# A change to a kernel

A Trainium2 kernel in Tile. Each change is traced through the code before it is run; then its result is given, and at the end why.

## The reference

~~~python
import math
import jax, jax.numpy as jnp
from jax import lax
import numpy as np
D_MODEL = 2048
BATCH = 1
SEQ = 1024
DEPTH = 1
PLE_DIM = 256
ATTN_WIDTH = D_MODEL // 2
POOL_WIDTH = D_MODEL - ATTN_WIDTH
HEAD_DIM = 64
N_HEADS = ATTN_WIDTH // HEAD_DIM
N_KV_HEADS = max(1, N_HEADS // 8)
KV_GROUP = N_HEADS // N_KV_HEADS
WINDOW = 128
BLOCK = WINDOW
POOL_WINDOWS = (2, 4, 8, 16)
N_POOL_GROUPS = len(POOL_WINDOWS)
POOL_GROUP_DIM = POOL_WIDTH // N_POOL_GROUPS
REL_BUCKETS = 32
REL_MAX_DIST = 128
LN_EPS = 1e-5
DEEPNORM_ALPHA = (2.0 * DEPTH) ** 0.25
DEEPNORM_BETA = (8.0 * DEPTH) ** -0.25
Q_COLS = N_HEADS * HEAD_DIM
KV_COLS = N_KV_HEADS * HEAD_DIM
SPLIT_SIZES = (Q_COLS, KV_COLS, KV_COLS, ATTN_WIDTH, POOL_WIDTH, POOL_WIDTH)
SPLIT_POINTS = tuple(int(c) for c in np.cumsum(SPLIT_SIZES)[:-1])
IN_COLS = int(sum(SPLIT_SIZES))
kernel_name = "hymba_swa_sink_pool_deepnorm"
def t5_causal_bucket(dist):
    max_exact = REL_BUCKETS // 2
    d = jnp.maximum(dist, 0)
    d_f = jnp.maximum(d, 1).astype(jnp.float32)
    large = max_exact + (jnp.log(d_f / max_exact) / math.log(REL_MAX_DIST / max_exact)
                         * (REL_BUCKETS - max_exact)).astype(jnp.int32)
    large = jnp.minimum(large, REL_BUCKETS - 1)
    return jnp.where(d < max_exact, d, large)
def band_geometry():
    qq = jnp.arange(BLOCK)[:, None]
    kk = jnp.arange(2 * BLOCK)[None, :]
    dist = qq + BLOCK - kk
    in_window = (dist >= 0) & (dist < WINDOW)
    return dist, in_window
def layer_norm(x, gain, bias):
    xf = x.astype(jnp.float32)
    mu = jnp.mean(xf, axis=-1, keepdims=True)
    var = jnp.mean(jnp.square(xf - mu), axis=-1, keepdims=True)
    y = (xf - mu) * lax.rsqrt(var + LN_EPS)
    return (y * gain.astype(jnp.float32) + bias.astype(jnp.float32)).astype(x.dtype)
def banded_sink_attention(q, k, v, sinks, bias_hqk, valid):
    B, S, _ = q.shape
    nblk = S // BLOCK
    qb = q.reshape(B, nblk, BLOCK, N_KV_HEADS, KV_GROUP, HEAD_DIM)
    pad = ((0, 0), (BLOCK, 0), (0, 0))
    kp = jnp.pad(k, pad).reshape(B, nblk + 1, BLOCK, N_KV_HEADS, HEAD_DIM)
    vp = jnp.pad(v, pad).reshape(B, nblk + 1, BLOCK, N_KV_HEADS, HEAD_DIM)
    kb = jnp.concatenate([kp[:, :-1], kp[:, 1:]], axis=2)
    vb = jnp.concatenate([vp[:, :-1], vp[:, 1:]], axis=2)
    scale = 1.0 / math.sqrt(HEAD_DIM)
    scores = jnp.einsum('bnqhgd,bnkhd->bnhgqk', qb, kb).astype(jnp.float32) * scale
    scores = scores + bias_hqk[None, None]
    scores = jnp.where(valid[None, :, None, None], scores, -1e30)
    s_sink = sinks.astype(jnp.float32).reshape(N_KV_HEADS, KV_GROUP)[None, None, :, :, None, None]
    m = jnp.maximum(jnp.max(scores, axis=-1, keepdims=True), s_sink)
    e = jnp.exp(scores - m)
    denom = jnp.sum(e, axis=-1, keepdims=True) + jnp.exp(s_sink - m)
    probs = (e / denom).astype(v.dtype)
    out = jnp.einsum('bnhgqk,bnkhd->bnqhgd', probs, vb)
    return out.reshape(B, S, N_HEADS * HEAD_DIM)
def multiscale_pool(u, w_pool, pool_scale):
    B, S, _ = u.shape
    ug = u.reshape(B, S, N_POOL_GROUPS, POOL_GROUP_DIM).astype(jnp.float32)
    cs = jnp.cumsum(ug, axis=1)
    t = jnp.arange(S)
    means = []
    for g, w in enumerate(POOL_WINDOWS):
        c = cs[:, :, g]
        lagged = jnp.pad(c[:, :S - w], ((0, 0), (w, 0), (0, 0)))
        count = jnp.minimum(t + 1, w).astype(jnp.float32)[None, :, None]
        means.append((c - lagged) / count)
    pooled = jnp.stack(means, axis=2)
    diff = (pooled - ug).astype(u.dtype)
    mixed = jnp.einsum('bsgc,gcd->bsgd', diff, w_pool)
    return mixed.reshape(B, S, POOL_WIDTH) * pool_scale
def hybrid_layer(x, p_i, w_in, b_in, w_out, sinks, w_pool, pool_scale, w_ple, w_gate_ple,
                 ln_gain, ln_bias, bias_hqk, valid):
    h = jnp.einsum('bsd,dc->bsc', x, w_in) + b_in
    q, k, v, g_attn, u_pool, g_pool = jnp.split(h, SPLIT_POINTS, axis=-1)
    a = banded_sink_attention(q, k, v, sinks, bias_hqk, valid) * jax.nn.silu(g_attn)
    b = multiscale_pool(u_pool, w_pool, pool_scale) * jax.nn.silu(g_pool)
    mix = jnp.einsum('bsc,cd->bsd', jnp.concatenate([a, b], axis=-1), w_out)
    ple = jax.nn.sigmoid(jnp.einsum('bsd,de->bse', x, w_gate_ple)) * jnp.einsum('bsp,pd->bsd', p_i, w_ple)
    return layer_norm(DEEPNORM_ALPHA * x + mix + ple, ln_gain, ln_bias)
def setup_inputs(seed: int = 0) -> dict:
    key = jax.random.key(seed)
    ks = jax.random.split(key, 14)
    f32 = jnp.float32
    x = jax.random.normal(ks[0], (BATCH, SEQ, D_MODEL), f32)
    p = jax.random.normal(ks[1], (DEPTH, BATCH, SEQ, PLE_DIM), f32)
    w_in = jax.random.normal(ks[2], (DEPTH, D_MODEL, IN_COLS), f32) * D_MODEL ** -0.5
    b_in = jax.random.normal(ks[3], (DEPTH, IN_COLS), f32) * 0.02
    w_out = jax.random.normal(ks[4], (DEPTH, D_MODEL, D_MODEL), f32) * (D_MODEL ** -0.5 * DEEPNORM_BETA)
    attn_sinks = jax.random.normal(ks[5], (DEPTH, N_HEADS), f32) * 0.5
    rel_bias = jax.random.normal(ks[6], (REL_BUCKETS, N_HEADS), f32) * 0.1
    w_pool = jax.random.normal(ks[7], (DEPTH, N_POOL_GROUPS, POOL_GROUP_DIM, POOL_GROUP_DIM), f32) * POOL_GROUP_DIM ** -0.5
    pool_scale = 1.0 + 0.1 * jax.random.normal(ks[8], (DEPTH, POOL_WIDTH), f32)
    w_ple = jax.random.normal(ks[9], (DEPTH, PLE_DIM, D_MODEL), f32) * PLE_DIM ** -0.5
    w_gate_ple = jax.random.normal(ks[10], (DEPTH, D_MODEL, D_MODEL), f32) * D_MODEL ** -0.5
    ln_gain = 1.0 + 0.02 * jax.random.normal(ks[11], (DEPTH, D_MODEL), f32)
    ln_bias = 0.02 * jax.random.normal(ks[12], (DEPTH, D_MODEL), f32)
    return {"x": x, "p": p, "w_in": w_in, "b_in": b_in, "w_out": w_out,
            "attn_sinks": attn_sinks, "rel_bias": rel_bias, "w_pool": w_pool,
            "pool_scale": pool_scale, "w_ple": w_ple, "w_gate_ple": w_gate_ple,
            "ln_gain": ln_gain, "ln_bias": ln_bias}
def reference(x, p, w_in, b_in, w_out, attn_sinks, rel_bias, w_pool, pool_scale, w_ple,
              w_gate_ple, ln_gain, ln_bias):
    S = x.shape[1]
    nblk = S // BLOCK
    dist, in_window = band_geometry()
    bias_hqk = jnp.transpose(rel_bias[t5_causal_bucket(dist)], (2, 0, 1)).astype(jnp.float32)
    bias_hqk = bias_hqk.reshape(N_KV_HEADS, KV_GROUP, BLOCK, 2 * BLOCK)
    k_pos = (jnp.arange(nblk) * BLOCK - BLOCK)[:, None, None] + jnp.arange(2 * BLOCK)[None, None, :]
    valid = in_window[None] & (k_pos >= 0)
    for i in range(DEPTH):
        x = hybrid_layer(x, p[i], w_in[i], b_in[i], w_out[i], attn_sinks[i], w_pool[i],
                         pool_scale[i], w_ple[i], w_gate_ple[i], ln_gain[i], ln_bias[i],
                         bias_hqk, valid)
    return x
_drawn_inputs = setup_inputs
def setup_inputs(seed=0):
    import zlib
    import numpy as np
    out = dict(_drawn_inputs(seed))
    spreads = {}
    factors = {'b_in': 8.0,
     'attn_sinks': 61.315,
     'rel_bias': 26.333,
     'pool_scale': 3.58,
     'ln_gain': 8.44,
     'ln_bias': 8.442}
    for name, (base, spread) in spreads.items():
        noise = np.random.default_rng([zlib.crc32(name.encode()), seed]).standard_normal(out[name].shape)
        drawn = base * np.exp(spread * noise) if base else spread * noise
        out[name] = __import__('jax').numpy.asarray(drawn.astype(out[name].dtype))
    for name, factor in factors.items():
        out[name] = (out[name] * factor).astype(out[name].dtype)
    return out
~~~

## The kernel

This version passes the check below. Parts that the changes do not touch are left out, as marked.

~~~python
from contextlib import ExitStack
import numpy as np
import concourse.bass as bass
import concourse.tile as tile
from concourse import mybir
from concourse.masks import make_identity
F32 = mybir.dt.float32
F32R = mybir.dt.float32r
AF = mybir.ActivationFunctionType
ALU = mybir.AluOpType
PSUM = bass.MemoryType.PSUM
DRAM = bass.MemoryType.DRAM
P = 128
T = 512
H = 4 * P
D = 2048
NB = 16
ALPHA = 2.0 ** 0.25
EPS = 1e-5
NEG = -1e30
Q0, KB, VB, GA0, U0, GP0 = 0, 8, 9, 10, 18, 26
C_BIN, C_PS, C_G, C_B, C_SINK, C_HEAD, C_N = 0, 34, 42, 58, 74, 138, 202
UNITS = {"p1": "b11", "p2": "b21", "p6": "t2", "p5": "t1", "p7": "t3", "p3": "b22", "p4": "t4"}
ALONE = ("p1", "p2", "p6", "p5", "p7", "p3", "p4")
BESIDE = ("p1", "p2", "p5", "p6", "p7", "p3", "p4")
PLAIN = ("a11", "a12", "a21", "a22")
BANKS = ("qa", "qb"), ("qa", "qb"), ("sc", "sc")
F1, F2 = 768, 256
RAWS = 5
EARLY = (0, 1, 6, 7)
POOL_MIX = {3: 13, 2: 14, 1: 13}
class Job:
    def __init__(self, w, b0, b1, half, first, done, tokens=2 * T, plain=False, ahead=None):
        self.ahead, self.filled, self.mean, self.apart, self.wait = ahead, False, False, False, 4
        self.w, self.b, self.half, self.first, self.done = w, (b0, b1), half, first, done
        self.tokens, self.plain = tokens, plain
class Layer:
    def __init__(self, ctx, tc, x, p, win, wgate, wout, wple, wpool, cst, rel, out):
# ... lines 39 to 43 left out
        self.ps = self.pool("ps", 1, space=PSUM)
# ... lines 45 to 55 left out
        self.cst = self.fix.tile([P, C_N], F32, name="cst")
# ... lines 57 to 63 left out
    def pool(self, n, b, ctx=None, **k):
        return (ctx or self.ctx).enter_context(self.tc.tile_pool(name=n, bufs=b, **k))
    def work_pool(self, n, b, ctx):
        return self.pool(n, b, ctx, side="right", reuse_waits="tile")
    def name(self, s):
        self.n += 1
        return f"{s}_{self.n}"
    def tile(self, pool, shape, tag, dt=F32, **k):
        return pool.tile(list(shape), dt, name=self.name(tag), tag=tag, **k)
    def slot(self, dt=F32):
        return self.tile(self.slots, [P, self.slot_n], "s", dt)
    def extra(self, dt=F32):
        return self.tile(self.extras, [P, T], "e", dt)
    def bank(self, tag, bufs, shape=(P, T)):
        return self.tile(self.ps, shape, tag, bufs=bufs)
    def scratch(self, s):
        n = self.name(s)
        return self.dram.tile([P, 2 * T], F32, name=n, tag=n)
    def c(self, i, n=1):
        return self.cst[:, i : i + n]
    def tt(self, out, a, b, op, eng=None):
        return (eng or self.nc.vector).tensor_tensor(out=out, in0=a, in1=b, op=op)
    def ident_act(self, out, a, bias=0.0, scale=1.0):
        self.nc.scalar.activation(out, a, AF.Identity, bias=bias, scale=scale)
    def lo(self, out, a, hi):
        return self.tt(out, a, hi.bitcast(F32), ALU.subtract)
    def mark(self, engine, ins):
        self.latest[engine] = ins.ins
        return ins
    def load(self, out, src):
        self.nc.sync.dma_start(out=out, in_=src)
        return out
    def aside(self, out, src):
        self.nc.gpsimd.dma_start(out=out, in_=src)
    def fetch(self, src, extra=False):
        s = self.extra() if extra else self.slot()
        return self.load(s[:, : src.shape[-1]], src)
    def split(self, src, extra=False):
        n = src.shape[-1]
        hi, lo = ((self.extra if extra else self.slot)(F32R)[:, :n] for _ in range(2))
        self.nc.scalar.copy(out=hi, in_=src)
        self.lo(lo, src, hi)
        return hi, lo
    def after(self, n, fn):
        self.todo.setdefault(self.clock + n, []).append(fn)
    def tick(self):
        self.clock += 1
        for fn in self.todo.pop(self.clock, []):
            fn()
    def later(self, n, fn):
        def run():
            with ExitStack() as ctx:
                for ins in self.latest.values():
                    ctx.enter_context(self.tc.issue_after(ins))
                fn()
        self.after(n, run)
    def drain(self):
        while self.todo:
            self.tick()
    def mm3(self, ps, w, x, start, stop):
        (wh, wl), (xh, xl) = w, x
        mm = self.nc.tensor.matmul
        mm(ps, wh, xh, start=start, stop=False, skip_group_check=True)
        mm(ps, wh, xl, start=False, stop=False, skip_group_check=True)
        return mm(ps, wl, xh, start=False, stop=stop, skip_group_check=True)
    def add(self, *jobs):
        order = PLAIN if jobs[0].plain else ALONE if len(jobs) == 1 else BESIDE
        self.groups.append((jobs, order))
        self.seq += [(j, o) for o in order for j in jobs]
    def feed_raw(self, until=None):
        while self.to_feed:
            job, i = self.to_feed[0]
            if self.ring[-RAWS] not in self.freed and (until is None or (until, 1) in self.ring):
                return
            self.to_feed.pop(0)
            t = self.tile(self.rp, [P, 2 * H], "raw")
            self.raw.setdefault(job, []).append(t)
            self.load(t, job.w[job.b[i], job.half])
            self.ring.append((job, i))
    def three_sums(self, job):
        r0, r1 = self.raw[job]
        a11, a21, a22 = r0[:, :H], r1[:, :H], r1[:, H:]
        s1 = self.s1[job] = self.tile(self.sp, [P, H], "s1")
        self.tt(s1, a21, a22, ALU.add)
        self.tt(a21, a11, a21, ALU.subtract)
        self.tt(a11, s1, a11, ALU.subtract)
    def make_unit(self, i):
# ... lines 151 to 167 left out
        hi, lo = self.tile(self.wp, [P, H], "wh", F32R), self.tile(self.wp, [P, H], "wl", F32R)
# ... lines 169 to 176 left out
    def units_to(self, n):
        while self.n_split < min(n, len(self.seq)):
            self.make_unit(self.n_split)
            self.n_split += 1
    def take(self):
        i = self.n_used
        self.n_used += 1
        self.units_to(i + 4)
        return self.unit.pop(i)
    def split_unit(self, u, src):
        hi, lo = self.x_set[u] = tuple(self.tile(self.xp[u], [P, 4, self.F], f"{u}{s}", F32R) for s in "hl")
        i = 0
        for r in src:
            cast = self.split_part(u, i, r)
            i += r.shape[1] if len(r.shape) == 3 else 1
        return cast if src else None
    def split_part(self, u, i, r):
        h, l = (t[:, i : i + r.shape[1]] if len(r.shape) == 3 else t[:, i] for t in self.x_set[u])
        cast = self.copy(h, r)
        self.lo(l, r, h)
        return cast
    def two(self):
        return self.tile(self.twos, [P, 2, self.F], "two")
# ... lines 200 to 202 left out
        def fetch(u, part=None):
            h, k = int(u[2]) - 1, 2 * (int(u[1]) - 1)
            if not part:
                r[u] = [self.two() for _ in range(2)]
            for i, t in enumerate(r[u]):
                src = get(h, k + i)
                if part is None:
                    (by or (nc.sync if first else nc.scalar)).dma_start(out=t, in_=src)
                elif i == 0 and part < 2:
                    self.load(t[:, part], src[:, part])
                elif i == 1 and part == 2:
                    self.load(t, src)
        def sub(u, a, b, place):
            out = []
            for k in range(2):
                o = r[place][k] if place else self.two()
                self.tt(o, r[a][k], r[b][k], ALU.subtract)
                if keep:
                    self.load(keep[u][k], o)
                out.append(o)
            r[u] = out
        split = lambda u: self.split_unit(u, r[u])
        def begin():
            self.F = F
            if first:
                first(fetch, r)
                return
            for i, u in enumerate(("b11", "b21", "b12", "b22")):
                self.later(1 + 2 * i, lambda u=u: fetch(u))
        def s0():
            if not first:
                split("b11")
        def s1():
            cast = split("b21")
            if first:
                self.gather_behind.append(cast.ins)
            sub("t1", "b12", "b11", "b11")
        def s2():
            split("t1")
            if first:
                self.later(2, lambda: sub("t2", "b22", "t1", None))
            else:
                sub("t2", "b22", "t1", None if keep else "t1")
        def s3():
            split("t2")
            sub("t3", "b22", "b12", "b12")
        def s4():
            split("t3")
            sub("t4", "b21", "t2", "b21")
# ... lines 252 to 254 left out
        def fetch(i):
            if i < 7:
                u = UNITS[BESIDE[i]]
                h, k = int(u[2:] or 1) - 1, 2 * (int(u[1]) - 1)
                r[u] = []
                for n in range(2):
                    src = keep[u][n] if u in keep else get(h, k + n)
                    r[u] += [self.fetch(src[:, m]) for m in range(2)]
# ... lines 263 to 268 left out
            def rest():
                for n in range(2, 4):
                    self.split_part(u, n, pieces[n])
                fetch(i + 3)
# ... lines 273 to 276 left out
        def begin():
            self.F = T
            self.after(6, lambda: fetch(0))
            self.after(9, lambda: fetch(1))
            self.after(12, lambda: fetch(2))
# ... lines 282 to 285 left out
        def make(second):
            b11, b12, b21, b22 = r
            if second:
                self.tt(b22, b22, b11, ALU.subtract)
                self.tt(b21, b21, b22, ALU.subtract)
            else:
                self.tt(b11, b12, b11, ALU.subtract)
                self.tt(b12, b22, b12, ALU.subtract)
            for u, t in (("t2", b22), ("t4", b21)) if second else (("t1", b11), ("t3", b12)):
                self.aside(keep[u][i][:, m], t)
# ... lines 296 to 300 left out
        def fetch(i):
            if i < 7:
                u = UNITS[BESIDE[i]]
                h, k = int(u[2:] or 1) - 1, 2 * (int(u[1]) - 1)
                r[u] = [self.load(self.two(), keep[u][n] if u in keep else get(h, k + n)) for n in range(2)]
        def step(i):
            u = UNITS[BESIDE[i]]
            self.split_unit(u, r.pop(u))
            fetch(i + 2)
        def begin():
            self.F = T
            self.after(5, lambda: fetch(0))
            self.after(7, lambda: fetch(1))
        return [begin] + [lambda i=i: step(i) for i in range(7)]
    def gather(self, dst, ps, first):
        if first:
            with ExitStack() as behind:
                if self.gather_behind:
                    behind.enter_context(self.tc.issue_after(self.gather_behind.pop()))
                self.mark("ACT", self.nc.scalar.copy(out=dst, in_=ps))
        else:
            self.mark("DVE", self.tt(dst, dst, ps, ALU.add))
    def add_to(self, dst, ps, first):
        self.gather(dst, ps, False)
    def finished(self, job, i, t):
        if job.first is None or job.filled:
            job.done(job.b[i], t)
            return
        self.nc.gpsimd.dma_start(out=t, in_=job.first(job.b[i]), accum_op=ALU.add)
        if job.ahead:
            job.ahead(job.b[i])
        self.later(job.wait + (i if job.apart else 0), lambda: job.done(job.b[i], t))
# ... lines 333 to 352 left out
    def product(self, job, o, s):
# ... lines 354 to 360 left out
        ps = s["p5" if o == "p3" else o if o in s else "p1"]
        mean = {"p1": 0, "p5": n}.get(o) if job.mean else None
        with self.in_turn("PE"):
            for k in range(4):
                f = slice(k * P, (k + 1) * P)
                mm = self.mm3(ps, (wh[:, f], wl[:, f]), (xh[:, k], xl[:, k]), k == 0 and o in s, k == 3 and mean is None)
        if self.turn.get("PE"):
            self.turn["PE"] = mm.ins
        if mean is not None:
            mm = self.less_mean(ps, mean)
        self.mark("PE", mm)
        into = self.add_to if s["filled"] else self.gather
        if o in ("p1", "p2"):
            into(c11, ps, o == "p1")
        elif o == "p5":
            into(c22, ps, True)
        elif o == "p6":
            into(c12, ps, True)
        elif o == "p7":
            into(c22, ps, False)
        elif o == "p3":
            into(c12, ps, False)
        else:
            into(c21, ps, True)
            for i, t in enumerate(s["out"]):
                self.finished(job, i, t)
    def run_plain(self, g):
        nc = self.nc
        (job,), order = self.groups[g]
        for i in range(2):
            ps = self.bank(BANKS[0][i], 2)[:, :F2]
            final = job.mean and i
            for u in range(2):
                wh, wl = self.take()
                for k in range(4):
                    f = slice(k * P, (k + 1) * P)
                    mm = self.mm3(ps, (wh[:, f], wl[:, f]), self.x_plain(4 * u + k), u + k == 0, False)
                if final and not u:
                    t = self.new_part(job.b[i])
                    nc.tensor.matmul(ps, self.ident, t, start=False, stop=False, skip_group_check=True)
                if u:
                    mm = self.less_mean(ps, F1)
                self.mark("PE", mm)
                self.feed_raw()
                if u and final:
# ... lines 406 to 412 left out
    def k_build(self, g, src):
        nc = self.nc
        s, o = slice(64 * g, 64 * g + 64), slice(64 - 64 * g, 128 - 64 * g)
        if not self.kk:
            self.kk = [self.tile(self.kv, [P, 2 * T], f"k{i}", F32R) for i in "hl"]
# ... lines 418 to 425 left out
    def v_build(self, g, src):
        nc = self.nc
        def build(h):
            vf = src[h]
            ps = self.bank(*((("tr", 1), ("sc", 2))[h != g]), (P, 4, 2, 64))
            for i in range(4):
                nc.tensor.transpose(ps[:, i].rearrange("p g d -> p (g d)"), vf[:, i * P : (i + 1) * P], self.ident)
            v = self.vv[h] = self.tile(self.kv, [P, 4, P], f"v{h}", F32R)
            d = self.vd[h] = self.tile(self.kv, [P, 3 + h, P], f"d{h}", F32R)
# ... lines 435 to 441 left out
        def differ(h, s, v32, d32, d, at):
            if h:
                self.tt(d32[:, 0], self.vv[0][:, 3, 0:64].bitcast(F32), v32[:, 0], ALU.subtract)
                self.tt(d32[:, 0], d32[:, 0], self.vv[0][:, 3, 64:128].bitcast(F32), ALU.add)
            self.tt(d32[:, 1:4], v32[:, 0:3], v32[:, 1:4], ALU.subtract)
            nc.scalar.copy(out=d[:, :, 0:64], in_=d32[:, at])
            self.lo(d[:, :, 64:128], d32[:, at], d[:, :, 0:64])
# ... lines 449 to 451 left out
    def queries(self, j, c):
        self.ident_act(c, c, self.b8[:, j : j + 1], 0.125)
        self.load(self.qd[j], c.rearrange("p h t -> p (h t)"))
    def heads(self, h, j, half, by):
        nc, g = self.nc, j // 4
        st = self.tile(self.sm, [P, 64], "st")
# ... lines 458 to 463 left out
        def begin():
            f = slice(h * T + 256 * half, h * T + 256 * half + 256)
            q = self.slot()[:, :T]
            rq.append(q)
            for i in range(2):
                self.load(two(q)[:, i], self.qd[j + i][:, f])
        def masks():
            for i in range(2):
                bias.append(self.slot()[:, :T].rearrange("p (e k) -> p e k", e=2))
                self.load(bias[i], self.rel[j + i])
        def split():
            q = rq[0]
            qs.extend([self.slot(F32R), self.slot(F32R)])
            a, b = slice(0, 64), slice(64, 128)
            nc.scalar.copy(out=qs[0][a, :T], in_=q[a, :T])
            self.lo(qs[0][b, :T], q[a, :T], qs[0][a, :T])
            nc.scalar.copy(out=qs[1][b, :T], in_=q[b, :T])
            self.lo(qs[1][a, :T], q[b, :T], qs[1][b, :T])
        def score(n, i):
# ... lines 483 to 486 left out
            for e in range(2):
                q = qs[e][:, 256 * i + n * P : 256 * i + n * P + P]
                for k, kk in enumerate(self.kk):
                    nc.tensor.matmul(ps[:, e, z:], q, kk[:, keys], start=k == 0, stop=k == 1)
            for e in range(2):
                c = 4 * n + 2 * i + e
# ... lines 493 to 495 left out
        def shift(n):
            f = slice(4 * n, 4 * n + 4)
            sink = self.c(C_SINK + 8 * j, 16).rearrange("p (i b e) -> p i b e", i=2, b=4)[:, :, block(n)]
            nc.vector.tensor_scalar(out=neg[:, f], in0=mx[:, f], scalar1=-1.0, scalar2=None, op0=ALU.mult)
            self.tt(sk[:, f].rearrange("p (i e) -> p i e", i=2), sink, neg[:, f].rearrange("p (i e) -> p i e", i=2), ALU.add)
            nc.scalar.activation(sk[:, f], sk[:, f], AF.Exp)
        def softmax(n, i):
            s, z = sc[n, i], P if none(n) else 0
            f = slice(4 * n + 2 * i, 4 * n + 2 * i + 2)
            for e in range(2):
                c = f.start + e
                nc.scalar.activation(s[:, e, z:], s[:, e, z:], AF.Exp, bias=neg[:, c : c + 1], accum_out=den[:, c : c + 1])
            self.tt(den[:, f], den[:, f], sk[:, f], ALU.add)
            nc.vector.reciprocal(out=rec[:, f], in_=den[:, f])
            if not z:
                self.tt(s[:, :, P:], s[:, :, 0:P], s[:, :, P:], ALU.add, nc.gpsimd)
        def share(n, i):
            cur = sc[n, i][:, :, P:]
            for e in range(2):
                c = 4 * n + 2 * i + e
                nc.scalar.activation(cur[:, e], cur[:, e], AF.Copy, scale=rec[:, c : c + 1])
        def trans(n):
            ps = self.bank("tr", 1)
            for i in range(2):
                for e in range(2):
                    o = (2 * i + e) * P
                    nc.tensor.transpose(ps[:, o : o + P], sc[n, i][:, e, P:], self.ident)
            hi, lo = pt[n] = [self.slot(F32R)[:, :T] for _ in range(2)]
            nc.scalar.copy(out=hi, in_=ps)
# ... lines 525 to 530 left out
        def value(n):
# ... lines 532 to 535 left out
            for i, (w, t) in enumerate(ms):
                nc.tensor.matmul(ps, w, t, start=i == 0, stop=i == len(ms) - 1)
            if not pre:
                pre.append(two(self.slot()[:, :T]))
# ... lines 540 to 556 left out
            for i in range(2):
                self.after(10 + 4 * n, lambda n=n, i=i: softmax(n, i))
                self.later(12 + 4 * n, lambda n=n, i=i: share(n, i))
            self.after(by + 10 + (by - 4) * n, lambda n=n: value(n))
    def gate_ahead(self, j):
        self.got["ga", j] = [self.fetch(self.pre[j][:, h * T : h * T + T]) for h in range(2)]
    def gate_attn(self, j, c, soon):
        nc = self.nc
        nc.scalar.activation(c, c, AF.Silu, bias=self.c(C_BIN + GA0 + j))
        for h, pre in enumerate(self.got.pop(("ga", j))):
            self.tt(c[:, h], pre, c[:, h], ALU.mult)
        store = lambda by: by(self.cc[j // 2][:, j % 2], c.rearrange("p h t -> p (h t)"))
        if soon:
            self.after(1, lambda: store(self.load))
        else:
            store(self.aside)
    def gate_pool(self, j, c):
        nc = self.nc
        nc.scalar.activation(c, c, AF.Silu, bias=self.c(C_BIN + GP0 + j))
        self.load(self.sgp[j], c.rearrange("p h t -> p (h t)"))
    def pool_u(self, j, c):
        g = j // 2
        self.ident_act(c, c, self.c(C_BIN + U0 + j))
        if j % 2 == 0:
            self.pool_first = [self.slot() for _ in range(2)]
            self.nc.gpsimd.memset(self.pool_first[0][:, 0:16], 0.0)
            self.nc.scalar.copy(out=self.pool_first[1][:, 0:16], in_=c[:, 0, T - 16 :])
            for h in range(2):
                self.nc.scalar.copy(out=self.pool_first[h][:, 16:], in_=c[:, h])
        self.load(self.ud[j], c.rearrange("p h t -> p (h t)"))
        if j % 2 == 0:
            return
        self.diff[j - 1], self.diff[j] = [None, None], [None, None]
        begin = max(0, self.pool_free - self.clock)
        n = 0
        for k in range(4):
            todo = self.window(j - 1 + k // 2, k % 2, k)
            if k == 2:
                n = max(n, 2 * (6 - begin))
            if k > 1:
                self.after(max(1, begin + n // 2 - 4), todo.pop(0))
            for op in todo:
                self.later(begin + n // 2 + 1, op)
                n += 1
        end = begin + (n + 1) // 2 + 1
        self.pool_free = self.clock + end
        f = slice((g % 2) * T, (g % 2) * T + T)
        at = max(end, POOL_MIX.get(g, 0))
        self.after(at - 6, lambda: self.got.update({("wp", g): self.fetch(self.wpool[g // 2][:, f])}))
        self.later(at - 1, lambda: self.got.update({("wp", g): self.split(self.got["wp", g])}))
        self.after(at - 4, lambda: self.got.update({("sg", g): [[self.fetch(self.sgp[2 * g + e][:, h * T : h * T + T]) for e in range(2)] for h in range(2)]}))
        self.later(at + 1, lambda: self.mix(g))
    def window(self, j, h, k):
        nc, g = self.nc, j // 2
        w = 2 << g
        s = {"u": None}
        ops = []
        def fetch():
            u = s["u"] = self.slot()
            if h:
                self.load(u, self.ud[j][:, T - 16 : 2 * T])
            else:
                nc.gpsimd.memset(u[:, 0:16], 0.0)
                self.load(u[:, 16:], self.ud[j][:, 0:T])
        def double(d, begun):
            cur = s.get("cur", s["u"])
            nxt = s["cur"] = self.slot()
            f = 16 if 2 * d == w else begun
            self.tt(nxt[:, f:], cur[:, f:], cur[:, f - d : T + 16 - d], ALU.add)
            if 2 * d == w and h == 0:
                self.tt(nxt[:, 16 : 16 + 16], nxt[:, 16 : 16 + 16], self.c(C_HEAD + 16 * g, 16), ALU.mult, nc.gpsimd)
        def less():
            cur = s["cur"]
            extra = k < 3
            nc.vector.scalar_tensor_tensor(out=cur[:, 16:], in0=cur[:, 16:], scalar=1.0 / w, in1=s["u"][:, 16:],
                                           op0=ALU.mult, op1=ALU.subtract)
            s["hi"], s["lo"] = ((self.extra if extra else self.slot)(F32R)[:, :T] for _ in range(2))
            nc.scalar.copy(out=s["hi"], in_=cur[:, 16:])
        def low():
            self.lo(s["lo"], s["cur"][:, 16:], s["hi"])
            self.diff[j][h] = (s["hi"], s["lo"])
        if k > 1:
            ops.append(fetch)
        else:
            s["u"] = self.pool_first[k]
        d, begun = 1, 1
        while d < w:
            ops.append(lambda d=d, begun=begun: double(d, begun))
            d *= 2
            begun += d
        return ops + [less, low]
    def mix(self, g):
        nc = self.nc
        wh, wl = (t.rearrange("p (k d) -> p k d", k=2) for t in self.got.pop(("wp", g)))
        gates = self.got.pop(("sg", g))
        for h in range(2):
            for e in range(2):
                ps = self.bank("sc", 2)
                for k in range(2):
                    s = slice(e * P, (e + 1) * P)
                    self.mm3(ps, (wh[:, k, s], wl[:, k, s]), self.diff[2 * g + k][h], k == 0, k == 1)
                j = 2 * g + e
                sg = gates[h][e]
                nc.vector.scalar_tensor_tensor(out=sg, in0=ps, scalar=self.c(C_PS + j), in1=sg, op0=ALU.mult, op1=ALU.mult)
                self.aside(self.cc[4 + j // 2][:, j % 2, h * T : h * T + T], sg)
    def in_turn(self, eng):
        ctx = ExitStack()
        if self.turn.get(eng):
            ctx.enter_context(self.tc.issue_after(self.turn[eng]))
        return ctx
    def copy(self, out, a):
        with self.in_turn("ACT"):
            ins = self.nc.scalar.copy(out=out, in_=a)
        if self.turn.get("ACT"):
            self.turn["ACT"] = ins.ins
        return ins
    def ple_load(self, i):
        self.ple_raw[i] = self.load(self.two(), self.wple[i].rearrange("p (b t) -> p b t", b=2))
    def ple_inputs(self):
        first = self.ple_raw[0] = self.two()
        w = self.wple[0].rearrange("p (b t) -> p b t", b=2)
        self.load(first[:, 0], w[:, 0])
        p = [self.two() for _ in range(2)]
        for h in range(2):
            for k in range(2):
                self.load(p[h][:, k], self.p[h][:, k])
            if not h:
                self.load(first[:, 1], w[:, 1])
        return p
    def ple_begin(self, p):
        part = lambda u, s, dt: self.tile(self.xp[u], [P, 4, T], f"{u}{s}", dt)
        self.ple_w = [part("t3", s, F32R) for s in "hl"]
        self.ple_p = [part("t4", s, F32R) for s in "hl"]
        out = [part("b22", s, F32R).bitcast(F32) for s in "hl"]
        self.ple_out = [t[:, 2 * i : 2 * i + 2] for t in out for i in range(2)]
        self.ple_split(0)
        for h in range(2):
            for k in range(2):
                hi, lo = (t[:, 2 * h + k] for t in self.ple_p)
                self.nc.scalar.copy(out=hi, in_=p[h][:, k])
                self.lo(lo, p[h][:, k], hi)
            if not h:
                self.ple_split(1)
    def ple_split(self, n):
        i = EARLY[n]
        raw = self.ple_raw[i // 2][:, i % 2]
        hi, lo = (t[:, n] for t in self.ple_w)
        self.nc.scalar.copy(out=hi, in_=raw)
        self.lo(lo, raw, hi)
    def ple_half(self, n, h, tags):
        i = EARLY[n]
        w = [t[:, n].rearrange("p (b k m) -> p b k m", b=2, k=2) for t in self.ple_w]
        ps = [self.bank(*tag) for tag in tags]
        with self.in_turn("PE"):
            for k in range(2):
                for b in range(2):
                    mm = self.mm3(ps[b], tuple(t[:, b, k] for t in w), tuple(t[:, 2 * h + k] for t in self.ple_p), k == 0, k == 1)
        self.turn["PE"] = mm.ins
        for b in range(2):
            out = self.copy(self.ple_out[(2 * n + b) % 4][:, h], ps[b])
        if n < 2:
            self.turn["ACT"] = out.ins
        for b in range(2):
            if h:
                self.aside(self.ple[2 * i + b], self.ple_out[(2 * n + b) % 4].rearrange("p h t -> p (h t)"))
        return out.ins
    def embed_in(self, r=None):
        if not r:
            r = []
            for i in range(4):
                self.after(1 + 2 * i, lambda i=i: r.append(self.fetch(self.p[i // 2][:, i % 2])))
            self.later(9, lambda: self.embed_in(r))
            return
        self.pp = {}
        for h in range(2):
            for k in range(2):
                r_ = r[2 * h + k]
                hi, lo = ((self.extra if 4 * h + 2 * k + i < 6 else self.slot)(F32R)[:, :T] for i in range(2))
                self.nc.scalar.copy(out=hi, in_=r_)
                self.lo(lo, r_, hi)
                self.pp[h, k] = (hi, lo)
    def embed_w(self, i):
        def make(r):
            self.we[i] = [t.rearrange("p (b k m) -> p b k m", b=2, k=2) for t in self.split(r)]
        if i not in EARLY:
            r = self.fetch(self.wple[i // 2][:, (i % 2) * T : (i % 2) * T + T])
            self.later(4, lambda: make(r))
    def embed(self, j, c):
        nc = self.nc
        nc.scalar.activation(c, c, AF.Sigmoid)
        x = self.got.pop(("x", j))
        ple = self.got.pop(("ple", j), None)
        def rest(h):
            if ple:
                ps = ple[h]
            else:
                ps = self.bank("sc", 2)
                for k in range(2):
                    self.mm3(ps, tuple(t[:, j % 2, k] for t in self.we[j // 2]), self.pp[h, k], k == 0, k == 1)
            self.tt(c[:, h], c[:, h], ps, ALU.mult)
            nc.vector.scalar_tensor_tensor(out=c[:, h], in0=x[h], scalar=ALPHA, in1=c[:, h], op0=ALU.mult, op1=ALU.add)
            if h:
                self.load(self.r[j], c.rearrange("p h t -> p (h t)"))
        for h in range(2):
            self.later(1 + 2 * (j % 2) + (h if ple else 1), lambda h=h: rest(h))
        if j % 2 and not ple:
            self.after(1, lambda: self.embed_w(j // 2 + 1))
    def embed_ahead(self, j):
        self.got["x", j] = [self.fetch(self.xb(h, j)) for h in range(2)]
        if j // 2 in EARLY:
            self.got["ple", j] = [self.fetch(self.ple[j][:, h * T : h * T + T]) for h in range(2)]
    def xb(self, h, k):
        return self.x[h, k // 2][:, k % 2]
    def centre_weights(self, at, by):
        nc = self.nc
        cells = [(b, h) for b in range(NB) for h in range(2)]
        sums = self.fix.tile([P, 8, NB], F32, name="wsum")
        mean = self.fix.tile([P, 8], F32, name="wmean")
        now, cws = [], [self.cw, self.cw2]
        def fetch(b, h):
            cws.append(cws.pop(0))
            now.insert(0, self.load(self.tile(cws[0], [P, H], "cw"), self.wout[b, 0][:, h * H : h * H + H]))
        def add_up(b, h):
            k = now.pop().rearrange("p (k m) -> p k m", k=4)
            nc.vector.reduce_sum(sums[:, 4 * h : 4 * h + 4, b : b + 1], k, axis=mybir.AxisListType.X)
        def take_mean():
            nc.vector.reduce_sum(mean.rearrange("p (k b) -> p k b", b=1), sums, axis=mybir.AxisListType.X)
            nc.vector.tensor_scalar(out=mean, in0=mean, scalar1=1.0 / D, scalar2=None, op0=ALU.mult)
        def centre(b, h):
            w = now.pop()
            k = w.rearrange("p (k m) -> p k m", k=4)
            m = mean[:, 4 * h : 4 * h + 4].rearrange("p (k m) -> p k m", m=1).broadcast_to([P, 4, P])
            self.tt(k, k, m, ALU.subtract)
            self.load(self.wc[b, 0][:, h * H : h * H + H], w)
        for step in (add_up, centre):
            for c in cells:
                self.after(at, lambda c=c: fetch(*c))
                self.later(at + 3, lambda c=c, step=step: step(*c))
                at += by if step is centre and c[0] % 3 else 2
            if step is add_up:
                self.later(at + 2, take_mean)
                at += 2
    def split_total(self, total, w, cut):
        self.nc.gpsimd.memset(w.bitcast(F32), 1.0 / 64)
        self.total_parts = []
        for i, e in cut:
            hi, lo = (self.tile(self.twos, [P, 2, F1 // 2], "two", F32R).rearrange("p h t -> p (h t)")[:, : e - i] for _ in range(2))
            self.nc.scalar.copy(out=hi, in_=total[:, i:e])
            self.lo(lo, total[:, i:e], hi)
            self.total_parts.append((slice(i, e), (hi, lo)))
    def mean_to_subtract(self, total, w):
        nc = self.nc
        h = F1 // 2
        for f, pieces in self.total_parts:
            ps = self.bank("sc", 2)
            for i, t in enumerate(pieces):
                nc.tensor.matmul(ps, w, t, start=i == 0, stop=i == 1)
            nc.scalar.activation(total[:, f], ps, AF.Copy, scale=-64.0 / D)
        step = self.one["new"]("q")[:, :h]
        self.tt(step, total[:, h:F1], total[:, :h], ALU.subtract)
        self.z, self.w64, self.total = {}, w, total
        a, b = slice(0, 64), slice(64, P)
        zs = [self.tile(self.twos, [P, 2, h], "two", F32R).rearrange("p h t -> p (h t)") for _ in range(2)]
        hi = self.one["new"]("hi")
        for at, src in ((0, total[:, :h]), (h, step), (F1, total[:, F1:])):
            n = src.shape[-1]
            z = self.z[at] = zs[at // F1][:, at % F1 : at % F1 + n]
            nc.scalar.copy(out=hi[b, :n], in_=src[b])
            nc.scalar.copy(out=z[a], in_=src[a])
            self.tt(z[b], src[b], hi[b, :n].bitcast(F32), ALU.subtract)
    def less_mean(self, ps, k):
        return self.nc.tensor.matmul(ps, self.w64, self.z[k], start=False, stop=True, skip_group_check=True)
    def norm_begin(self, n, at, new):
        return dict(n=n, at=at, new=new, d={}, parts=[], cut=[(i, min(i + T, n)) for i in range(0, n, T)])
    def norm_square(self, L, j, d, wait=1):
        L["d"][j] = d
        last = len(L["d"]) == NB
        q = L["new"]("sq" if not L["parts"] else "q")
        self.nc.scalar.activation(q, d, AF.Square)
        if not L["parts"] or (last and not L["at"] == 0):
            L["parts"].append(q)
        else:
            self.later(wait, lambda: self.tt(L["parts"][0], L["parts"][0], q, ALU.add))
    def norm_sums(self, sums, a, first, last):
        for b in range(a.shape[-1] // P):
            self.nc.tensor.matmul(sums[:, b : b + 1], a[:, b * P : (b + 1) * P], self.ones, start=first and b == 0, stop=last,
                                  skip_group_check=True)
    def norm_scale(self, L, wait=0):
        nc, n = self.nc, L["n"] // P
        st = self.tile(self.sm, [P, 64], "st")
        var, rstd = st[:, :n], st[:, 32 : 32 + n]
        sums = self.bank("pv", 1, (P, 16))
        for i, a in enumerate(L["parts"]):
            self.norm_sums(sums, a, i == 0, i == len(L["parts"]) - 1)
        nc.vector.tensor_scalar(out=var, in0=sums[:, :n], scalar1=1.0 / D, scalar2=EPS, op0=ALU.mult, op1=ALU.add)
        self.tt(rstd, var, self.mhalf[:, :n], ALU.pow, nc.gpsimd)
        each = [rstd[:, b : b + 1].broadcast_to([P, P]) for b in range(n)]
        if wait:
            L["a"] = L["parts"][0]
            def spread():
                for i, e in L["cut"]:
                    ps = self.bank("sc", 2)[:, : e - i]
                    for b in range(i // P, e // P):
                        nc.tensor.matmul(ps[:, b * P - i : b * P - i + P], each[b], self.ident, start=b * P == i, stop=True, skip_group_check=True)
                    nc.scalar.copy(out=L["a"][:, i:e], in_=ps)
            self.later(wait, spread)
        else:
            L["a"] = self.bank("sc", 2)[:, : L["n"]]
            for b in range(n):
                nc.tensor.matmul(L["a"][:, b * P : b * P + P], each[b], self.ident, start=b == 0, stop=True, skip_group_check=True)
    def norm_out(self, L, j):
        d = L["d"].pop(j)
        self.tt(d, d, L["a"], ALU.mult)
        self.ident_act(d, d, self.c(C_B + j), self.c(C_G + j))
        for i, e in L["cut"]:
            h, f = divmod(L["at"] + i, T)
            (self.aside if j < NB - 2 else self.load)(self.out[h, j][:, f : f + e - i], d[:, i:e])
# ... lines 874 to 891 left out
    def run(self):
        nc, tc, fix = self.nc, self.tc, self.fix
        self.cw = self.pool("cw", 1)
        warm = nc.const_aps.tensor(1.0, (P, 256), mybir.dt.bfloat16)
        wps = self.bank("tr", 1)[:, :256]
        for i in range(18):
            nc.tensor.matmul(wps, warm[:, :P], warm, start=True, stop=True)
        hid = [self.scratch("h") for _ in range(34)]
        gat = [self.scratch("g") for _ in range(NB)]
# ... lines 901 to 911 left out
        self.cc = [self.dram.tile([P, 2, 2 * T], F32, name=f"cc{i}", tag=f"cc{i}") for i in range(8)]
        kept = {u: [self.dram.tile([P, 2, T], F32, name=f"{u}{k}", tag=f"{u}{k}") for k in range(2)] for u in ("t1", "t2", "t3", "t4")}
        kept_pool = {u: [self.dram.tile([P, 2, T], F32, name=f"p{u}{k}", tag=f"p{u}{k}") for k in range(2)] for u in ("t1", "t2", "t3", "t4")}
# ... lines 915 to 924 left out
        def keep(where):
            return lambda b, c: self.load(where[b], flat(c))
        def kept_part(where):
            return lambda b: halves(where[b])
        def finish(b, c):
            if b in (KB, VB):
                self.aside(kvd[b], flat(c))
            else:
                self.queries(b - Q0, c)
        def consume(w):
            def done(b, c):
                if w is wgate:
                    self.embed(b, c)
                elif b >= GP0:
                    self.gate_pool(b - GP0, c)
                elif b >= U0:
                    self.pool_u(b - U0, c)
                else:
                    self.gate_attn(b - GA0, c, b in s3[-4].b + s3[-3].b)
            return done
        def jobs(todo, half, first, done, tokens=2 * T, ahead=None):
            return [Job(w, b0, b1, half, first(w), done(w), tokens, ahead=ahead) for w, b0, b1 in todo]
# ... lines 947 to 953 left out
        for j in s3[-2:]:
            j.apart = True
        mixed = [(wout, *p) for p in pairs(0, 8)]
        centred = [(self.wc, *p) for p in pairs(4, 6) + pairs(0, 2)]
        s4 = jobs(mixed, 1, lambda w: kept_part(self.r), lambda w: lambda b, c: self.co_done(b, c))
        s5 = jobs(centred, 0, lambda w: lambda b: co[b][:, :F1].rearrange("p (h t) -> p h t", h=2), lambda w: lambda b, c: self.first_done(b, c), F1)
        for j in s5[2:]:
            j.mean = True
        for j in s5[-2:]:
            j.filled = True
        s6 = [Job(w, b0, b1, 0, None, lambda b, c: self.second_done(b, c), F2, plain=True) for w, b0, b1 in centred]
        s6[-1].mean = True
        for j in s4[-2:] + s5[:-2]:
            j.wait = 6
        for j in s2[:5]:
            j.wait = 5
        for j in s5[:2]:
            j.apart = True
        s5[1].wait = 7
        self.add(*s1[:3])
# ... lines 974 to 991 left out
        def part_of_six(b):
            six.append(six.pop(0))
            return self.tile(six[-1], [P, 2, T], "part")
# ... lines 995 to 998 left out
        for job in s1[:3]:
            self.raw[job] = [self.tile(self.rp if job is not s1[2] or i else r1, [P, 2 * H], "raw") for i in range(2)]
# ... lines 1001 to 1003 left out
        def piece(job, t, f):
            self.load(self.raw[job][t][:, f], job.w[job.b[t], job.half][:, f])
        lo, up, all_ = slice(0, H), slice(H, 2 * H), slice(0, 2 * H)
        def first(fetch, r):
            ple_p = self.ple_inputs()
            fetch("b11", 0)
            piece(s1[0], 0, lo)
# ... lines 1011 to 1024 left out
            self.load(self.cst, self.cst_src)
            self.ple_begin(ple_p)
            self.ple_half(0, 0, (("tr", 1), ("pv", 1)))
            self.ple_half(1, 0, (("qa", 2), ("qa", 2)))
# ... lines 1029 to 1044 left out
        def early(*at):
            if at == (2, 1):
                self.turn.pop("ACT")
            if at in turn:
                out = self.ple_half(*turn[at], (("tr", 1), ("pv", 1)))
                if at == (2, 0):
                    self.turn["ACT"] = out
            elif at == (1, 0):
                self.ple_split(2)
                self.ple_split(3)
        self.run_group(0, steps, before=early)
        self.turn.clear()
        self.ident = fix.tile([P, P], F32, name="ident")
        make_identity(nc, self.ident)
        self.ones = fix.tile([P, 1], F32, name="ones")
        nc.gpsimd.memset(self.ones, 1.0)
        self.mhalf = fix.tile([P, 8], F32, name="mhalf")
        nc.gpsimd.memset(self.mhalf, -0.5)
        self.b8 = fix.tile([P, 8], F32, name="b8")
# ... lines 1064 to 1071 left out
        self.new_part = lambda b: self.tile(pp, [P, 2, T], "part")
# ... lines 1073 to 1076 left out
        def build_kv(b, build, group, halves=(0, 1)):
            src = {h: self.slot()[:, :T] for h in halves}
            for h in halves:
                self.aside(src[h], kvd[b][:, h * T : h * T + T])
            self.later(2, lambda: build(group, src))
# ... lines 1082 to 1133 left out
        def co_done(b, c):
            self.aside(co[b], flat(c))
            if b == 0:
                csum.append(self.tile(d0, [P, 2 * T], "csum", bufs=1))
                nc.scalar.copy(out=csum[0], in_=flat(c))
            else:
                self.tt(csum[0], csum[0], flat(c), ALU.add)
        self.co_done = co_done
        tail = ExitStack()
        def renew(i):
            u = UNITS[BESIDE[i]]
            operand[u].close()
            self.xp[u] = self.work_pool(f"y_{u}", 1, tail)
            make_attended[i]()
# ... lines 1148 to 1163 left out
        def new_d(b):
            if b in filled:
                return filled[b]
            i = len(turn)
            turn.append(b)
            if i < 4 or i >= 10:
                return self.tile(d0 if i < 4 else d2, [P, 2, half], "d")
            return flat(part_of_six(b))[:, :F1].rearrange("p (h t) -> p h t", h=2)
        for b in range(4):
            filled[b] = self.tile(d2, [P, 2, half], "d")
# ... lines 1174 to 1178 left out
        w64 = self.tile(d0, [P, P], "w64", F32R, bufs=1)
# ... lines 1180 to 1182 left out
        one = self.one = self.norm_begin(F1, 0, lambda kind: self.tile(lns, [P, F1], "sq" if kind == "sq" else "q", F32R if kind == "hi" else F32,
                                                                       bufs=1 if kind == "sq" else 2))
        def first_done(b, c):
            if 4 <= b < 8:
                self.tt(flat(c), flat(c), csum[0][:, :F1], ALU.add)
            self.norm_square(one, b, flat(c))
        self.first_done = first_done
        hi, lo = [], []
        def last_operand(k):
            if k % 2 == 0:
                for t, s in ((hi, "h"), (lo, "l")):
                    u = ("b11", "b21")[k // 2]
                    t.append(self.tile(self.xp[u], [P, 4, half], f"{u}{s}", F32R).rearrange("p k t -> p (k t)"))
            f = slice((k % 2) * 2 * F2, (k % 2) * 2 * F2 + 2 * F2)
            h, l = (t[k // 2][:, f].rearrange("p (k t) -> p k t", k=2) for t in (hi, lo))
            nc.scalar.copy(out=h, in_=rest_x[k])
            self.lo(l, rest_x[k], h)
# ... lines 1200 to 1204 left out
        g += n5
        self.x_plain = lambda k: tuple(t[k // 4][:, (k % 4) * F2 : (k % 4) * F2 + F2] for t in (hi, lo))
        cells, self.cells = [], []
        def cell():
            if not cells:
                u = ("t1h", "t1l", "t2h", "t2l")[cell.n]
                t = self.tile(self.xp[u[:2]], [P, 4, half], u).rearrange("p k t -> p (k t)")
                self.cells.append(t)
                cells.extend(t[:, i * F2 : i * F2 + F2] for i in range(6))
                cell.n += 1
            return cells.pop(0)
# ... lines 1216 to 1222 left out
        def new(kind):
            if kind == "q":
                qs.append(qs.pop(0))
                return qs[-1]
            return cell()
# ... lines 1228 to 1241 left out
def _bucket(d):
    large = 16 + (np.log(np.float32(max(d, 1)) / np.float32(16)) / np.float32(np.log(8.0)) * np.float32(16)).astype(np.int32)
    return d if d < 16 else min(int(large), 31)
def _blocks(w):
    return np.ascontiguousarray(w.reshape(2, 8, P, -1, P).transpose(3, 0, 2, 1, 4)).reshape(-1, 2, P, 1024)
# ... lines 1247 to 1268 left out
def build(nc, tc, a, out):
    with ExitStack() as ctx:
        Layer(ctx, tc, a["x"], a["p"], a["win"], a["wgate"], a["wout"], a["wple"], a["wpool"], a["cst"], a["rel"], out).run()
def kernel(**inputs):
    import concourse.bacc as _bacc
    from concourse.bass_utils import run_bass_kernel_spmd as _run
    arrays = _layout(**{k: np.asarray(v) for k, v in inputs.items()})
    nc = _bacc.Bacc("TRN2", target_bir_lowering=False, num_devices=1, dynamic_dma_scratch_size=1024)
    a = {k: nc.dram_tensor(f"in_{k}", v.shape, F32, kind="ExternalInput").ap() for k, v in arrays.items()}
    out = nc.dram_tensor("out_0", (2, NB, P, T), F32, kind="ExternalOutput").ap()
    with tile.TileContext(nc) as tc:
        build(nc, tc, a, out)
    r = _run(nc, [{f"in_{k}": v for k, v in arrays.items()}], core_ids=[0])
    o = r.results[0]["out_0"]
    return np.ascontiguousarray(o.transpose(0, 3, 1, 2)).reshape(1, 1024, D)
~~~

## The check

Each version is built for the chip and then run in the instruction-level simulator with its race detector on. The run must end, and the outputs must be finite and agree with the reference within bounds. A version can fail by a data race, a semaphore race, a deadlock, NaN or inf, wrong values, a read of memory that it has not written, or a refusal by the build. The simulator fills memory that was never written with NaN and refuses most reads of bytes that still belong to an earlier tile. Tile gives a tile its slot at its first write; tiles of one tag take their slots in the order in which the code first writes them, while other ready work may be reordered; a deadlock over slots is found when the kernel is built.

## Change 1, to the kernel above

~~~diff
--- before.py
+++ after.py
@@ -709,8 +709,10 @@
         ps = [self.bank(*tag) for tag in tags]
         with self.in_turn("PE"):
             for k in range(2):
-                for b in range(2):
-                    mm = self.mm3(ps[b], tuple(t[:, b, k] for t in w), tuple(t[:, 2 * h + k] for t in self.ple_p), k == 0, k == 1)
+                for u, v in ((0, 0), (1, 0), (0, 1)):
+                    for b in range(2):
+                        mm = self.nc.tensor.matmul(ps[b], w[u][:, b, k], self.ple_p[v][:, 2 * h + k], start=k + u + v == 0,
+                                                   stop=k + v == 2, skip_group_check=True)
         self.turn["PE"] = mm.ins
         for b in range(2):
             out = self.copy(self.ple_out[(2 * n + b) % 4][:, h], ps[b])
~~~

### Trace

1. The diff has one hunk, in `ple_half`. The inner `for b in range(2): mm = self.mm3(...)` becomes a loop over `(u, v)` in `(0,0), (1,0), (0,1)` with `b` innermost, issuing `nc.tensor.matmul` directly. Buffers touched: the two PSUM banks `ps[0]`, `ps[1]` (tags `tr`/`pv`, `qa`/`qa` or `qb`/`qb`), the SBUF operands `w[u][:, b, k]` from `self.ple_w`, and `self.ple_p[v][:, 2*h+k]`. No tile, tag, DMA or pool is added.

2. Which products are formed? `mm3` unpacks `(wh, wl), (xh, xl)` and issues wh·xh, wh·xl, wl·xh. `w` is a list built from `self.ple_w = [part("t3", s, F32R) for s in "hl"]`, so `w[0]` is high and `w[1]` low. `ple_p` is likewise high, low. The new pairs give (0,0)=wh·xh, (1,0)=wl·xh, (0,1)=wh·xl. The set of three is the same; only the order of the last two changes. Per bank there are 2×3 = 6 matmuls, before and after.

3. Are the start flags right? `start=k + u + v == 0` parses as `(k+u+v) == 0`, since addition binds tighter than comparison. At k=0: (0,0) gives 0, True; (1,0) gives 1, False; (0,1) gives 1, False. At k=1: sums 1, 2, 2, all False. So start is True once per `b`, on that bank's first matmul. The old code passed `k == 0` to `mm3`, which used it only on its first product: the same placement.

4. Are the stop flags right? `k + v == 2` needs k=1 and v=1: only (0,1) at k=1, which is the last pair of the last k. (1,0) at k=1 gives 1, False. So stop is True once for each b, on each bank's sixth matmul. Old: stop on wl·xh at k=1, also the sixth.

5. Two accumulation groups are now interleaved at a finer grain: could b=1's start clear b=0's bits? Order at k=0: bank0 start, bank1 start, bank0 wl·xh, bank1 wl·xh, and so on. By the Trainium skill's PSUM page, a first matmul clears bits over the whole 2 KiB bank it writes and only that bank. `bank` has shape (128, 512) F32, 2048 bytes, one full bank per tile. `("tr",1),("pv",1)` are different tags; `("qa",2),("qa",2)` and `("qb",2),("qb",2)` are each two tiles of one tag with two slots. Hence `ps[0]` and `ps[1]` are distinct live tiles in distinct banks, and interleaving is harmless. The old code already alternated at k granularity.

6. Does the first-write order of the tiles change? `ps[0]` is still first written before `ps[1]`, both by the first two matmuls. Does the second `qa` tile need the first released? Two slots serve two tiles, and neither write waits for the other. For h=0 and h=1 the tiles are read by `self.copy` after the sixth matmul on each, as before. Slot cycles are unaltered.

7. Are operands legal? `w[u][:, b, k]`: `t[:, n].rearrange("p (b k m) -> p b k m", b=2, k=2)` splits 512 into 2×2×128, so the slice is [128,128] F32R. The moving operand is [128,512] F32R. Output is [128,512] F32. These are the very slices `mm3` received. `skip_group_check=True` is kept on all.

8. Are the bytes written at that time? `ple_split(n)` writes both `ple_w` halves at n; `ple_begin` writes all `ple_p` before `ple_half(0, 0)`. For n=2, 3 `early` calls `ple_split(2)` and `(3)` at (1,0); the call list `turn` is left out, but the same tiles are read by the same call as before, so no read moves to an earlier call. wl is read second rather than third; Tile's tracked dependence on `self.lo` still holds that matmul.

9. Does `mm` still name the last TensorE instruction? The last trip is k=1, (0,1), b=1, whose return is the raw matmul; `mm3` returned a matmul result too. `self.turn["PE"] = mm.ins` then works alike. `with self.in_turn("PE")` still covers every matmul, so each carries the edge behind the previous turn's instruction on PE. The copies read `ps[b]`; bank 0's last matmul now precedes bank 1's last by one instruction, and the copy waits on its own tile through the dependence.

10. Could the sum change numerically? Reordering two small correction terms changes fp32 rounding only, at about 1e-7 relative, before a sigmoid product and layer norm. No bound is threatened.

11. Forecast: nothing fails. The riskiest new access is the bank-alternating accumulation; it is closed by `ps = [self.bank(*tag) for tag in tags]` giving two full banks and by `start=k + u + v == 0` firing once in each. A pass is expected.

Verdict before the run: it passes the check (chance of passing: 96 in 100).

### Result

The version passed the check. It also gave the right result on a Trainium2 chip.

## Why change 1 passed

A near version produced NaN or inf:

~~~text
NonfiniteError: ple_102_198 has 65536 nan elements, 100%
~~~

From that version to this one:

~~~diff
--- before.py
+++ after.py
@@ -710,8 +710,8 @@
         with self.in_turn("PE"):
             for k in range(2):
-                for i, j in ((0, 0), (1, 0), (0, 1)):
+                for u, v in ((0, 0), (1, 0), (0, 1)):
                     for b in range(2):
-                        mm = self.nc.tensor.matmul(ps[b], w[i][:, b, k], self.ple_p[j][:, 2 * h + k], start=k + i + j == 0,
-                                                   stop=k + j == 2, skip_group_check=True)
+                        mm = self.nc.tensor.matmul(ps[b], w[u][:, b, k], self.ple_p[v][:, 2 * h + k], start=k + u + v == 0,
+                                                   stop=k + v == 2, skip_group_check=True)
         self.turn["PE"] = mm.ins
         for b in range(2):
~~~

The most fragile place is the name of the new loop variables. `ple_half` sets `i = EARLY[n]`, and after the matmuls reads it in `self.aside(self.ple[2 * i + b], ...)`. The passing loop uses `u, v`, which nothing else in `ple_half` reads, so `i` keeps its value: 0, 1, 6 or 7, giving destinations 0 to 3 and 12 to 15.

The near version looped `for i, j in ((0, 0), (1, 0), (0, 1))`. Python loop variables outlive the loop, so `i` ended at 0 on every call, and every store went to `self.ple[0]` or `self.ple[1]`. The other six DRAM tiles were never written, yet `embed_ahead` fetches `self.ple[j]` for each `j // 2 in EARLY`. The message, `ple_102_198 has 65536 nan elements, 100%`, fits a fetch of 128 × 512 elements, one half of such a tile; which of the six tiles it names is not printed. The deciding rule is Python scoping in the code.

The arithmetic also holds: the products stay high·high, low·high and high·low, `start` is true once per bank and `stop` once, on the sixth matmul. The two banks are separate tiles of one full 2 KiB bank, and the Trainium skill's PSUM page confines the clearing of bits to the written bank.

The trace in hindsight. The forecast was right. Steps 2 to 5 decided the arithmetic: the same three products, one start and one stop per bank, and separate banks. The trace left out the name check, though: step 9 tested only that `mm` survives the loop, and never asked whether `u` and `v` overwrite a name read later, such as `i` in `self.ple[2 * i + b]`. That was the near version's fault, and this version does not have it. Step 8 rested partly on the left-out `turn` list, and step 10's size of the rounding change was an estimate; the pass shows that neither broke this run, though it does not measure the rounding, and the chip result agrees.

To carry over. When a rewrite adds loop variables inside an existing Python function, check each new name against every name that the function reads after the loop, above all one that picks a DMA destination.
